# A change to a kernel

A Trainium2 kernel in raw Bass. Each change is traced through the code before it is run; then its result is given, and at the end why.

## The inputs

From the reference program:

~~~python
D_MODEL = 1024
BATCH = 1
SEQ = 256
DEPTH = 2
PL_DIM = 256
N_EVEN = (DEPTH + 1) // 2
N_ODD = DEPTH // 2
CONV_A_WIDTH = D_MODEL
CONV_A_KERNEL = 3
GDN_HEADS = 8
GDN_HEAD_DIM = 128
GDN_WIDTH = GDN_HEADS * GDN_HEAD_DIM
GDN_CONV_KERNEL = 4
GDN_CHUNK = 64
HGRN_HEAD_DIM = 128
HGRN_WIDTH = 2 * D_MODEL
HGRN_HEADS = HGRN_WIDTH // HGRN_HEAD_DIM
HGRN_CHUNK = 32
EVEN_IN = 4 * CONV_A_WIDTH + 4 * GDN_WIDTH + 2 * GDN_HEADS
EVEN_MIX = CONV_A_WIDTH + GDN_WIDTH
ODD_IN = 4 * HGRN_WIDTH
ODD_MIX = HGRN_WIDTH
DEEPNORM_ALPHA = (2.0 * DEPTH) ** 0.25
DEEPNORM_BETA = (8.0 * DEPTH) ** -0.25
NORM_EPS = 1e-5
DEPTH_2 = 1
HEAD_DIM = 64
N_HEADS = D_MODEL // HEAD_DIM
ML_HEADS = N_HEADS // 4
FOX_HEADS = (N_HEADS - ML_HEADS) // 2
MOBA_HEADS = N_HEADS - ML_HEADS - FOX_HEADS
FOX_W = FOX_HEADS * HEAD_DIM
ML_W = ML_HEADS * HEAD_DIM
MOBA_W = MOBA_HEADS * HEAD_DIM
Q_BLOCK = 128
ML_CHUNK = 64
ML_CONV = 4
MOBA_BLOCK = 256
MOBA_TOPK = 3
ALIBI_MAX = 8.0
EPS = 1e-6
def setup_inputs(seed=0):
    out = dict(first_inputs(seed))
    for name, value in second_inputs(seed + 1).items():
        if name != "x":
            out[name + "_2"] = value
    return out
def setup_inputs(seed=0):
    import zlib
    import numpy as np
    out = dict(_drawn_inputs(seed))
    spreads = {}
    factors = {'a_log': 2.791,
     'gdn_norm_g': 8.0,
     'lower_bounds': 8.0,
     'hgrn_norm_g': 8.0,
     'b_ada_2': 6.011,
     'norm1_g_2': 8.0,
     'norm2_g_2': 8.0,
     'fox_f_bias_2': 8.0,
     'fox_q_g_2': 8.0,
     'fox_k_g_2': 8.0,
     'ml_conv_b_2': 189.711,
     'ml_i_bias_2': 200.0,
     'ml_f_bias_2': 64.0,
     'ml_h_g_2': 58.32,
     'moba_q_g_2': 8.0,
     'moba_k_g_2': 8.0}
    for name, (base, spread) in spreads.items():
        noise = np.random.default_rng([zlib.crc32(name.encode()), seed]).standard_normal(out[name].shape)
        drawn = base * np.exp(spread * noise) if base else spread * noise
        out[name] = __import__('jax').numpy.asarray(drawn.astype(out[name].dtype))
    for name, factor in factors.items():
        out[name] = (out[name] * factor).astype(out[name].dtype)
    return out
~~~

## The kernel

This version passes the check below. Parts that the changes do not touch are left out, as marked.

~~~python
import math
from contextlib import ExitStack
import numpy as np
import concourse.bass as bass
from concourse import mybir
F32 = mybir.dt.float32
F32R = mybir.dt.float32r
U32 = mybir.dt.uint32
ALU = mybir.AluOpType
ACT = mybir.ActivationFunctionType
AX = mybir.AxisListType
P = 128
# ... lines 13 to 29 left out
FF = D_FF // P
FOX, ML, MOBA = 6, 4, 6
HD = 64
NEG = -1e30
SCALE64 = HD ** -0.5
SCALE128 = 128 ** -0.5
C_ID, C_TRIU, C_BD = 0, P, 2 * P
C_LVL = 3 * P
C_N = C_LVL + NL * P
NORM_AT = 10240
_SIZES = [("conv_b", 96), ("conv_a", 24), ("gdn_g", 1), ("hgrn_g", 1), ("lb", 32), ("n1", 8), ("n2", 8),
          ("mlw", 16), ("mlb", 4), ("mlg", 2), ("bada", 32), ("c", 8), ("foxq", 1), ("foxk", 1),
          ("mobaq", 1), ("mobak", 1), ("a_log", 8), ("dt", 8), ("gate_bias", 14)]
VC = {}
_at = 0
for _n, _s in _SIZES:
    VC[_n] = _at
    _at += _s
V_N = _at
QT = {"fq": 0, "fk": 3, "mq": 6, "mk": 8, "mo": 10, "bq": 12, "bk": 15}
N_QT = 18
A2_SC = N_QT * T + 10 * 3 * P + 2 * 10 * P + 2 * 2 * T
HEADS = FOX + ML + MOBA
TAIL_ADA = [[(0,), (1,)], [(8,), (9,)]]
WHOLE = ("ada", "pl")
MOD_ROW = [0, 0, 1, 1, None, None, 2, 2, 3, 3, None, None]
SQ_SLOTS = [(0, 1, 2), (0, 1, 3)]
NG = FOX + 2 * ML
class Step:
    def __init__(self, kind, args, engines, banks, slabs, readers, opens, read_in=None):
        self.kind, self.args, self.engines, self.banks = kind, args, engines, banks
        self.slabs, self.readers, self.opens = slabs, readers, opens
        self.name = (kind,) + args
        self.read_in = read_in or self.name
        self.late, self.until = 0, 0
def plan(stage):
    script, slabs = [], []
    ring, open_banks = [0], [()]
    def step(kind, *args, on, banks=(), slab=(), readers=None, opens=True, read_in=None):
        at = []
        for s in slab:
            if s not in slabs:
                slabs.append(s)
            at.append(slabs.index(s))
        if readers is None:
            readers = "".join(e for e in on if e in "SV")
        script.append(Step(kind, args, on, tuple(banks), at, readers, opens, read_in))
    def unit(kind, *args, on, slab=None, readers=None):
        step(kind, *args, on=on, banks=(4 + ring[0] % 4,), slab=(slab,) if slab else (), readers=readers)
        ring[0] += 1
    def unit_tokens(kind, *args, on, slab, parts, part, readers=None):
        if part == 0:
            ring[0] += ring[0] % 2
            open_banks[0] = (4 + ring[0] % 4, 5 + ring[0] % 4)
            ring[0] += 2
        last = part == parts - 1
        step(kind, *args, part, on=on if last else "T", banks=open_banks[0], slab=(slab + (part,),),
             readers=(readers if last else ""), opens=part == 0)
    def later(f, *args, **kw):
        return lambda: f(*args, **kw)
    def pair(name, g, on, readers=None):
        return [later(unit, name, g, p, on=on, slab=(name, g, p), readers=readers) for p in range(2)]
    def token_pair(name, *a, on, parts=2, readers=None):
        return [later(unit_tokens, name, *a, on=on, slab=(name,) + a, parts=parts, part=k, readers=readers)
                for k in range(parts)]
    def ada(i):
        def first():
            unit("ada", i, 0, on="T", slab=("ada", i, 0), readers="")
        def second():
            ring[0] -= 1
            step("ada", i, 1, on="TS", banks=(4 + ring[0] % 4,), slab=(("ada", i, 1),), opens=False)
            ring[0] += 1
            unit("adat", i, on="TV")
        return [lambda: (first(), second())]
    def interleave(chain, fill, late=0):
        chain = [c if isinstance(c, tuple) else (c, 1.0) for c in chain]
        fill = list(fill)
        rate, owed = len(fill) / sum(w for _, w in chain), 0.5
        filled = []
        def put():
            n = len(script)
            fill.pop(0)()
            filled.extend(script[n:])
        for c, w in chain:
            c()
            owed += rate * w
            while owed >= 1 and fill:
                put()
                owed -= 1
# ... lines 119 to 125 stand in the diff
                u()
        for n in range(2):
            step("pl", layer, n, on="TS", banks=(2 * n, 2 * n + 1), slab=[("pl", layer)])
        step("lna", layer, on="VS")
        for i in TAIL_ADA[layer][0]:
            ada(i)[0]()
        step("lnb", layer, on="V")
        for k in range(2):
            step("xt", 2 * layer, k, on="TSV", banks=(2 * k, 2 * k + 1))
        for n in range(2):
            for u in token_pair("gate", layer, n, on="TSV", readers="S"):
                u()
        for i in TAIL_ADA[layer][1]:
            ada(i)[0]()
        if layer == 0:
            for k in range(2):
                step("xt", 1, k, on="TSV", banks=(2 * k, 2 * k + 1))
    step("setup", on="SGV")
    step("xs", on="SV")
    for u in pair("k", 0, "TVS", readers="V"):
        u()
    step("ba", on="TV", banks=(0,))
    step("ba1", on="SV")
    step("ba2", on="SV")
    step("c1", on="SV")
    def conv(name, g):
        return pair(name, g, on="TVS", readers="V")
    def gdn(g):
        out = [later(step, "gt", g, on="G"),
               later(step, "gc", g, on="TVS", banks=(0, 1, 2)),
               later(step, "gc2", g, on="V"),
               later(step, "norm", "q", g, on="TSV", banks=(2, 3), readers="V"),
               later(step, "vtr", g, on="TV", banks=(0, 1)),
               later(step, "gk", g, on="TV", banks=(2,)),
               later(step, "gkk", g, on="TV", banks=(0, 1, 2, 3))]
        for i in range(NL):
            for c in range(NT):
                out.append((later(step, "gp", g, i, c, on="TV", banks=(c,)), 0.5 * c))
            for c in range(NT):
                out.append((later(step, "gu", g, i, c, on="TV",
                                  banks={0: (c,), NL - 1: (2 + c,)}.get(i, (c, 2 + c))), 1.0 * c))
        out += [later(step, "gv", g, 0, on="TS", banks=(0,)),
                later(step, "gs", g, on="TS", banks=(1,)),
                later(step, "gks", g, on="TV", banks=(2,)),
                later(step, "gv", g, 1, on="TS", banks=(3,)),
                later(step, "go", g, on="TS", banks=(0, 1)),
                later(step, "gr", g, on="TSV", banks=(2, 3), readers="V")]
        return out
    def norm_k(g):
        return later(step, "norm", "k", g, on="TSV", banks=(0, 1), readers="V")
    for u in conv("v", 0) + [norm_k(0)] + conv("q", 0):
        u()
    a = []
    for hf in range(2):
# ... lines 180 to 187 stand in the diff
    if stage == 0:
        return script, slabs
    def hgrn(g):
        out = []
        for i in range(NL):
            out.append((later(step, "hm", g, i, on="T", banks=(0, 1) if i % 2 else (2, 3), readers="V",
                              read_in=("hp", g, i)), 1.0))
            if i:
                out.append((later(step, "hp", g, i - 1, on="V"), 0.0))
            if i + 2 <= NL:
                out.append((later(step, "hx", g, i + 2, on="VS"), 0.0))
            out.append((later(step, "hy", g, i + 1, on="VG"), 0.0))
        more = g + 1 < HGRN_GROUPS
        out += [(later(step, "hp", g, NL - 1, on="V"), 0.0)]
        if more:
            out += [(later(step, "hf", g + 1, on="SV"), 0.0),
                    (later(step, "hx", g + 1, 0, on="VS"), 0.0)]
        out += [(later(step, "hc", g, on="TS", banks=(2,)), 0.7),
                (later(step, "ho", g, on="TS", banks=(0, 1)), 1.0)]
        if more:
            out += start(g + 1)[2:]
        out += [(later(step, "hr", g, on="TSV", banks=(2, 3), readers="V"), 1.0)]
        return out
    def start(g):
        return [(later(step, "hf", g, on="SV"), 1.0),
                (later(step, "hx", g, 0, on="VS"), 0.0),
                (later(step, "hd", g, on="TV", banks=(0, 1)), 1.0),
                (later(step, "hx", g, 1, on="VS"), 0.0),
                (later(step, "hy", g, 0, on="VG"), 0.0)]
    def gates(g):
        return pair("f", g, "TSV", readers="S") if g < HGRN_GROUPS else []
    def queries(g):
        return pair("q1", g, "TS") if g < HGRN_GROUPS else []
    def values(g):
        return token_pair("i", g, on="TS", readers="S")
    step("lb", on="VS")
    step("lb2", on="V")
    for u in gates(0) + queries(0):
        u()
# ... lines 227 to 233 stand in the diff
    if stage == 1:
        return script, slabs
    def feat(j):
        if j in (3, 4):
            unit("feat", j, on="TVS", slab=("feat", j), readers="V")
        else:
            unit("feat", j, on="TS", slab=("feat", j))
    step("rms", 0, on="S")
    for i in (4,):
        ada(i)[0]()
    step("rmsb", 0, on="V")
    for k in range(2):
        step("xt", 4, k, on="TSV", banks=(2 * k, 2 * k + 1))
    for c in range(NT):
        unit("gates", c, on="TV")
    feat(8)
    step("ga", on="VS")
    feat(0)
    step("gb", on="VS")
    feat(1)
    step("gd", on="V")
    step("gsp", on="GV")
    feat(2)
    step("qn", 0, on="TSV", banks=(0, 1, 2), readers="V")
    step("gcol", on="TV", banks=(3,))
    feat(3)
    step("grow", 0, on="TV", banks=(0, 1, 2))
    feat(4)
    step("grow", 1, on="TV", banks=(0, 1))
    feat(5)
    step("gm", on="VS")
    feat(6)
    feat(7)
    step("qn", 1, on="TSV", banks=(0, 1, 2), readers="V")
    step("mb", on="V")
    for n in range(2):
        for u in token_pair("val", n, on="TS", readers="S"):
            u()
    fill = ada(5)
    for n in range(HEADS + 2):
        if 1 <= n <= HEADS:
            step("ratio", n - 1, on="V")
        if n < HEADS:
            step("score", n, on="TV" if FOX <= n < FOX + ML else "TVS", banks=(n % 2,), readers="V")
        if n % 2 and fill:
            fill.pop(0)()
        if 1 <= n <= HEADS:
            step("turn", n - 1, on="TS", banks=(2,))
        if n >= 2:
            if n % 2 == 0:
                step("pv", n - 2, on="T", banks=(3,))
            else:
                step("pv", n - 2, on="TS" if FOX < n - 2 < FOX + ML else "TSV", banks=(3,), opens=False)
        if n == 14:
            step("mln", on="TSV", banks=(0,), readers="V")
    for n in range(2):
        for u in token_pair("out2", n, on="TV", readers="V"):
            u()
    step("mod", 1, on="V")
    step("rms", 1, on="S")
    for i in (10, 11):
        ada(i)[0]()
    step("rmsb", 1, on="V")
    for k in range(2):
        step("xt", 5, k, on="TSV", banks=(2 * k, 2 * k + 1))
    for j in range(FF):
        unit("ff", j, on="TSV", slab=("ff", j))
    for n in range(2):
        for u in token_pair("down", n, on="TV", parts=6, readers="V"):
            u()
    return script, slabs
def with_splits(script, slabs):
    use, last_use = [None] * len(slabs), [None] * len(slabs)
    for n, s in enumerate(script):
        for i in s.slabs:
            last_use[i] = n
            if use[i] is None:
                use[i] = n
    halved = [i for i, name in enumerate(slabs) if name[0] not in WHOLE]
    splits = []
    for k, i in enumerate(halved):
        before = 0 if k < LEAD else use[halved[k - LEAD]]
        before = max([before] + [last_use[j] + 1 for j in range(i - RAW_RING + 1) if j not in halved])
        splits.append((max(before, 1 + (k > 0)) - 0.5, Step("split", (k, i), "SV", (), [], "", True)))
    at = list(enumerate(script))
    by_place = lambda steps: [s for _, s in sorted(steps, key=lambda a: a[0])]
    behind = [(min(n + s.late, max(n, s.until - 0.75)), s) for n, s in at]
    order = {"T": script, "G": script, "S": by_place(splits + behind), "V": by_place(splits + behind)}
    order = {e: [s for s in steps if e in s.engines] for e, steps in order.items()}
    return by_place(splits + at), order, {i: k for k, i in enumerate(halved)}
STAGE = 2
def build(nc, wst, x_in, xt_in, pt_in, wba, wga, cst_in, msk_in, vec_in, lnrow, out):
    script, slabs = plan(STAGE)
    script, order, split_no = with_splits(script, slabs)
    where = {s.name: n for n, s in enumerate(script)}
    assert len(where) == len(script)
    counts = {e: {s.name: n + 1 for n, s in enumerate(steps)} for e, steps in order.items()}
    last_use = {}
    for n, s in enumerate(script):
# ... lines 333 to 335 left out
    with ctx:
# ... lines 337 to 347 left out
        def after(eng, engine, *name):
            assert engine in script[where[name]].engines, name
# ... lines 350 to 490 left out
        def bank_of(*name):
            return script[where[name]].banks[0]
# ... lines 493 to 501 left out
        conv_units = [s.name for s in script if s.kind in ("k", "q", "v")]
# ... lines 503 to 505 left out
        def _(sp):
            def slab(i):
                if i >= RAW_RING:
# ... lines 509 to 511 left out
                    else:
                        sp.wait_ge(done["T"], counts["T"][script[last_use[before]].name])
# ... lines 514 to 532 left out
        def _(pe):
            def mm(o, lhsT, rhs, start=True, stop=True):
                return pe.matmul(o, lhsT, rhs, start=start, stop=stop)
            def claim(step):
                n = where[step.name]
                for b in step.banks if step.opens else ():
                    before = [s for s in script[:n] if b in s.banks]
# ... lines 540 to 675 left out
            def t_out(step, layer, n, part):
# ... lines 677 to 679 left out
                else:
                    after(pe, "V", "hr", HGRN_GROUPS - 1)
# ... lines 682 to 733 left out
            def t_hd(step, g):
                after(pe, "S", "q1", g, 1)
                after(pe, "V", "hf", g)
# ... lines 737 to 767 left out
            def t_hr(step, g):
                after(pe, "S", "ho", g)
# ... lines 770 to 841 left out
            parts = {"ba": t_ba, "k": unit2, "q": unit2, "v": unit2, "zb": unit2, "ah": unit2, "ac": unit2,
                     "az": unit2, "ab": unit2, "gc": t_gc, "norm": t_norm, "vtr": t_vtr, "gk": t_gk, "gkk": t_gkk,
                     "gp": t_gp, "gu": t_gu, "gv": t_gv, "gs": t_gs, "gks": t_gks, "go": t_go, "gr": t_gr,
                     "out": t_out, "pl": t_pl, "xt": t_xt, "gate": t_gate, "f": unit1, "q1": unit1, "z1": unit1,
                     "i": t_i, "ada": t_ada, "adat": t_adat, "hd": t_hd, "hm": t_hm, "hc": t_hc, "ho": t_ho,
                     "hr": t_hr, "gates": t_gates, "feat": t_feat, "val": t_val, "qn": t_qn, "gcol": t_gcol,
# ... lines 848 to 855 left out
        def _(act):
# ... lines 857 to 868 left out
            def s_split(k, i):
                act.wait_ge(slab_loaded[i % RAW_RING], 16 * (i // RAW_RING + 1))
                if k >= SPLIT_RING:
                    act.wait_ge(done["T"], counts["T"][script[last_use[halved[k - SPLIT_RING]]].name])
# ... lines 873 to 939 left out
            def s_zb(g, p):
                after(act, "T", "zb", g, p)
                if g:
                    after(act, "V", "gr", 0)
                return fn(tiles(ZB, 2 * p, 2), PS[:, bank_of("zb", g, p), :], ACT.Silu)
            def s_ah(hf, p):
                after(act, "T", "ah", hf, p)
                if hf or p:
                    after(act, "V", "ac", *((hf, 0) if p else (0, 1)))
                return fn(AH, PS[:, bank_of("ah", hf, p), :], ACT.Copy)
            def s_az(hf, p):
                after(act, "T", "az", hf, p)
                if hf or p:
                    after(act, "V", "ab", *((hf, 0) if p else (0, 1)))
                return fn(AZ, PS[:, bank_of("az", hf, p), :], ACT.Silu)
# ... lines 955 to 958 left out
            def s_pl(layer, n):
                after(act, "T", "pl", layer, n)
                after(act, "V", *(("gr", 1) if layer == 0 else ("hr", HGRN_GROUPS - 1)))
# ... lines 962 to 989 left out
            def s_ada(i, part):
                after(act, "T", "ada", i, 1)
                before = [s for s in script[:where[("ada", i, 1)]] if s.kind == "adat"]
# ... lines 993 to 998 left out
            def s_f(g, p):
# ... lines 1000 to 1002 left out
                if g >= 1:
                    after(act, "V", "hf", g - 1)
                if g >= 2:
                    after(act, "V", "hr", g - 2)
# ... lines 1007 to 1010 left out
            def s_q1(g, p):
                after(act, "T", "q1", g, p)
                if g >= 2:
                    after(act, "V", "hr", g - 2)
                return fn(tiles(HQ, g % 2 * HG + 2 * p, 2), PS[:, bank_of("q1", g, p), :], ACT.Silu)
            def s_z1(g, p):
                after(act, "T", "z1", g, p)
                if g:
                    after(act, "V", "hr", g - 1)
                return fn(tiles(HZ, 2 * p, 2), PS[:, bank_of("z1", g, p), :], ACT.Silu)
# ... lines 1021 to 1040 left out
            def s_ho(g):
                after(act, "T", "ho", g)
# ... lines 1043 to 1045 left out
            def s_hr(g):
                after(act, "T", "hr", g)
# ... lines 1048 to 1118 left out
            parts = {"setup": s_setup, "c1": s_c1, "split": s_split, "xs": s_xs, "ba1": s_ba1, "ba2": s_ba2, "k": s_conv("k"),
                     "q": s_conv("q"), "v": s_conv("v"), "gc": s_gc, "norm": s_norm, "gv": s_gv, "gs": s_gs,
                     "go": s_go, "gr": s_gr, "zb": s_zb, "ah": s_ah, "az": s_az, "pl": s_pl, "xl": s_xl, "lna": s_lna,
                     "xt": s_xt, "gate": s_gate, "ada": s_ada, "lb": s_lb, "f": s_f, "q1": s_q1,
                     "z1": s_z1, "i": s_i, "hf": s_hf, "hx": s_hx, "hc": s_hc, "ho": s_ho,
                     "hr": s_hr, "rms": s_rms, "feat": s_feat, "qn": s_qn, "ga": s_ga, "gb": s_gb, "val": s_val,
# ... lines 1125 to 1133 left out
        def _(dve):
# ... lines 1135 to 1140 left out
            def conv(acc, src, weight, taps):
                for a in range(2):
                    last = ts(acc[:, a, :], src[:, a, :], weight(a, taps - 1), None, ALU.mult)
                for back in range(1, taps):
                    link(last)
                    for a in range(2):
                        last = stt(acc[:, a, back:T], src[:, a, 0:T - back], weight(a, taps - 1 - back),
                                   acc[:, a, back:T], ALU.mult, ALU.add)
                return last
# ... lines 1150 to 1206 left out
            def v_conv(kind, first):
                def part(g, p):
# ... lines 1209 to 1213 left out
                    return conv(two(CV[:, i % 2, :]), two(PS[:, bank_of(kind, g, p), :]),
# ... lines 1215 to 1271 left out
            def v_gr(g):
                after(dve, "S", "gr", g)
                after(dve, "S", "zb", g, 1)
                return gated(OT, RO, v("gdn_g"), flat(ZB), KC + g * HG)
            def v_ac(hf, p):
                after(dve, "T", "ac", hf, p)
                after(dve, "S", "ah", hf, p)
                link(tt(AH, AH, PS[:, bank_of("ac", hf, p), :], ALU.mult))
                return conv(two(AC), two(AH), lambda a, j: v("conv_a", (hf * HG + 2 * p + a) * 3 + j), 3)
            def v_ab(hf, p):
                after(dve, "T", "ab", hf, p)
                after(dve, "S", "az", hf, p)
                link(tt(AC, AC, PS[:, bank_of("ab", hf, p), :], ALU.mult))
                link(tt(AC, AC, AZ, ALU.mult))
                return split_y(AC, hf * HG + 2 * p, 2)
# ... lines 1287 to 1353 left out
            def v_hf(g):
                after(dve, "S", "hf", g)
# ... lines 1356 to 1361 left out
            def v_hd(g):
                after(dve, "T", "hd", g)
                if g:
                    after(dve, "T", "ho", g - 1)
# ... lines 1366 to 1395 left out
            def v_hp(g, i):
                after(dve, "T", "hm", g, i)
                return dve.copy_predicated(HA, rep(lvl[i].bitcast(U32), 8), heads8(script[where[("hm", g, i)]].banks[0]))
            def v_hr(g):
                after(dve, "S", "hr", g)
                after(dve, "S", "z1", g, 1)
# ... lines 1402 to 1413 left out
            def v_gates(c):
                after(dve, "T", "gates", c)
                return tt(GA[:, c, :], PS[:, bank_of("gates", c), 0:NG], v("gate_bias", 0, NG), ALU.add)
# ... lines 1417 to 1454 left out
            def v_feat(j):
                after(dve, "T", "feat", j)
                return conv(two(CV2[:, j % 2, :]), two(PS[:, bank_of("feat", j), :]),
# ... lines 1458 to 1530 left out
            parts = {"setup": v_setup, "split": v_split, "xs": v_xs, "wg": v_wg, "pv": v_pv, "ba": v_ba, "ba1": v_ba1, "ba2": v_ba2, "c1": v_c1, "k": v_conv("k", 8), "q": v_conv("q", 0),
# ... lines 1532 to 1534 left out
                     "adat": v_adat, "mod": v_mod, "lb": v_lb, "lb2": v_lb2, "f": v_f, "hf": v_hf, "hd": v_hd,
                     "hx": v_hx, "hy": v_hy, "hp": v_hp, "hr": v_hr, "rmsb": v_rmsb, "gates": v_gates,
# ... lines 1537 to 1548 left out
        def _(pool):
# ... lines 1550 to 1565 left out
            def g_hy(g, i):
# ... lines 1567 to 1569 left out
                elif g and i:
                    after(pool, "V", "hr", g - 1)
# ... lines 1572 to 1599 left out
def _slab(name, w):
    kind, a = name[0], name[1:]
    narrow = {"q": ("even", 4096), "k": ("even", 5120), "v": ("even", 6144), "zb": ("even", 7168),
              "ah": ("even", 0), "ac": ("even", 1024), "ab": ("even", 2048), "az": ("even", 3072),
              "q1": ("odd", 0), "f": ("odd", 2048), "z1": ("odd", 6144)}
    if kind in narrow:
# ... lines 1606 to 1608 left out
    elif kind in ("feat", "ff"):
# ... lines 1610 to 1677 left out
~~~

## The check

Each version is built for the chip and then run in the instruction-level simulator with its race detector on. The run must end, and the outputs must be finite and agree with the reference within bounds. A version can fail by a data race, a semaphore race, a deadlock, NaN or inf, wrong values, a read of memory that it has not written, or a refusal by the build. The simulator fills memory that was never written with NaN and refuses most reads of bytes that still belong to an earlier tile.

## Change 1, to the kernel above

~~~diff
--- before.py
+++ after.py
@@ -119,7 +119,8 @@
         while fill:
             put()
         for s in filled:
-            s.late, s.until = late, len(script)
+            if min(s.banks) >= 4:
+                s.late, s.until = late, len(script)
     def tail(layer):
         for n in range(2):
             for u in token_pair("out", layer, n, on="TV", parts=4, readers="V"):
@@ -180,8 +181,8 @@
         for p in range(2):
             a += [later(unit, name, hf, p, on=on, slab=(name, hf, p))
                   for name, on in (("ah", "TS"), ("ac", "TV"), ("az", "TS"), ("ab", "TV"))]
-    interleave(gdn(0), pair("zb", 0, "TS") + conv("k", 1) + conv("v", 1) + [norm_k(1)] + conv("q", 1) + a[:6])
-    interleave(gdn(1), pair("zb", 1, "TS") + a[6:])
+    interleave(late=3, chain=gdn(0), fill=pair("zb", 0, "TS") + conv("k", 1) + conv("v", 1) + [norm_k(1)] + conv("q", 1) + a[:6])
+    interleave(late=3,chain=gdn(1), fill=pair("zb", 1, "TS") + a[6:])
     step("wg", on="V")
     step("xl", on="S")
     tail(0)
@@ -227,7 +228,7 @@
     interleave(start(0), values(0))
     for g in range(HGRN_GROUPS):
         last = g == HGRN_GROUPS - 1
-        interleave(hgrn(g), gates(g + 1) + pair("z1", g, "TS") + queries(g + 1)
+        interleave(late=7,chain=hgrn(g), fill=gates(g + 1) + pair("z1", g, "TS") + queries(g + 1)
                    + (sum([ada(i) for i in (2, 3, 6, 7)], []) if last else values(g + 1)))
     step("mod", 0, on="V")
     tail(1)
~~~

### Trace

1. Diff, hunk by hunk.
 - `interleave`'s tail: `late`/`until` now go only to filled steps with `min(s.banks) >= 4`, the ring units in banks 4 to 7.
 - GDN: both calls get `late=3`; fills are `zb`, `k`, `v`, `norm`, `q`, `ah/ac/az/ab`.
 - HGRN: each group gets `late=7`; fills are `f`, `z1`, `q1`, `i`, or `ada` in the last group.
 No buffer, shape or instruction is new. Only the queue order of S and V changes.

2. What `late` does. `behind = [(min(n + s.late, max(n, s.until - 0.75)), s) ...]` feeds only `"S"` and `"V"`; `"T": script, "G": script` stay in script order. `counts` is built from the new `order`, so each named wait still names the right increment. Data ordering through `after` therefore survives. The question left is a cycle: T blocks on a delayed S step, while S has in front of it a step that needs a later T step.

3. First hunk, norm. `norm_k(1)` has banks (0, 1), so it stays at its place. Its input `k,1,1` lies at least three script places earlier (two `v` units lie between), so at `+3` it ties at worst, and the stable sort keeps the earlier script step first. That fill dependency keeps its order.

4. GDN fills, `late=3`. `zb`, `ah` and `az` are S evacuations of T units; the chain reads `zb` only in `v_gr`: `after(dve, "S", "zb", g, 1)`, far behind the first two fills. Bank reuse comes four units later, so an evacuation at `+3` still precedes the script place of the reusing unit. The `ab` chain keeps its relative order, since all its units shift alike, with `until` bounding the end. Nothing printed makes a cycle here; `claim`'s body is left out.

5. HGRN, `late=7`, group g=0. Does T need a delayed unit inside the same interleave? Yes: `start(g + 1)[2:]` puts `hd` of group 1 into the chain, and `t_hd` has `after(pe, "S", "q1", g, 1)`. So place `q1,1,1` by hand.
 NL's definition is left out; take 7, one mask per doubling up to P=128. Chain weights: seven `hm` at 1.0, `hc` 0.7, `ho` 1.0, `hd` 1.0, `hr` 1.0, the rest 0; sum 10.7. Fill is `f`x2, `z1`x2, `q1`x2, `i`x2 = 8; rate 0.7477, `owed` starts at 0.5.

6. Cumulative puts: after hm0 1.25 gives f0; hm2 2.74 gives f1; hm3 3.49 gives z1 p0; hm4 4.24 gives z1 p1; hm6 5.73 gives q1 p0; hc 6.26 gives q1 p1; ho 7.005 gives the first `i` part; hd 7.75 gives none; hr 8.5 gives the last `i` part.
 With `q1,1,1` at script place n: `ho` n+1, `i` part 0 n+2, `hd,1` n+3, `hx,1,1` n+4, `hy,1,0` n+5, `hr,0` n+6, `i` part 1 n+7, `until` = n+8.

7. Key of `q1,1,1` on S: min(n+7, max(n, n+7.25)) = n+7. `hr,0` is a chain step with `late` 0, on "TSV", key n+6. S thus reaches `hr,0` before `q1,1,1`.
 `s_hr(0)` opens with `after(act, "T", "hr", g)`. T's queue runs `hd,1` (n+3) before `hr,0` (n+6). `t_hd(1)` waits for S's `q1,1,1`. That S instruction is behind the blocked `s_hr(0)`.
 The cycle is S hr0 → T hr0 → T hd1 → S q1(1,1) → S hr0. It rests on printed waits and queue order only; timing cannot break it.

8. Dependence on NL. With 6, the rate is 8/9.7 and after `hc` the total is 6.03, so `q1` p1 again follows `hc`. With 5 it follows `ho`, and `until` still leaves it after `hr`. The cycle does not hang on that left-out constant.

9. Last group, briefly. The third `ada` lands between `hc` and `ho`; its S part moves behind `s_ho`, which waits for `T ho`. If `t_adat` (left out) waits for that S part, a second cycle stands there.

10. Weighing. No access loses its named wait, so a race is not indicated. The group-0 cycle is certain on every schedule, and values never reach the output. As forecast: the kernel hangs in the first HGRN group, with S at `hr,0` and T at `hd,1`.

Verdict before the run: it deadlocks (chance of passing: 4 in 100).

### Result

The version deadlocked.

~~~text
DeadlockException: Deadlock detected!
simulate(): machine quiescent with 7 timeline(s) still parked — deadlock:
  Core 0: PE waits for ACT, ACT waits for DVE, DVE waits for PE.
  Core 0: PE is stuck at I-3867 (EventSemaphore, just before kernel.py:536): scalar_done (Sem101) is 140 and must be >= 144. ACT I-8731 (Activation, kernel.py:1036) would add 1, but comes 1 instruction after I-8730, where ACT is stuck; 230 more instructions would add to it.
  Core 0: ACT is stuck at I-8730 (Activation, kernel.py:1035): vector_done (Sem102) is 205 and must be >= 207. DVE I-10736 (TensorTensor, kernel.py:1367) would add 1, but comes 1 instruction after I-10735, where DVE is stuck; 266 more instructions would add to it.
  Core 0: DVE is stuck at I-10735 (EventSemaphore, just before kernel.py:1367): tensor_done (Sem100) is 160 and must be >= 161. PE I-3875 (Matmult, kernel.py:536) would add 1, but comes 8 instructions after I-3867, where PE is stuck; 209 more instructions would add to it.
  Core 0: PL is stuck at I-12141 (EventSemaphore, just before kernel.py:1582): scalar_done (Sem101) is 140 and must be >= 141. ACT I-8731 (Activation, kernel.py:1036) would add 1, but comes 1 instruction after I-8730, where ACT is stuck; 230 more instructions would add to it.
  Core 0: SP is stuck at I-226 (DMACopy, kernel.py:516): vector_done (Sem102) is 205 and must be >= 210. DVE I-10736 (TensorTensor, kernel.py:1367) would add 1, but comes 1 instruction after I-10735, where DVE is stuck; 266 more instructions would add to it.
~~~

## Trying a fix

Step 7's cycle, met earlier: PE waits in `hd,1` for scalar 144, `q1,1,1`; ACT sits at count 141, likely `hx,1,1`, wanting vector 207; DVE, in `hd,1`, wants tensor 161. `q1` must keep its place; step 9's `ada`/`adat` are left in theirs too. The other ring units can stay late.

~~~diff
--- before.py
+++ after.py
@@ -120,5 +120,5 @@
             put()
         for s in filled:
-            if min(s.banks) >= 4:
+            if min(s.banks) >= 4 and s.kind not in ("q1", "ada", "adat"):
                 s.late, s.until = late, len(script)
     def tail(layer):
~~~

`q1,1,1` returns to key n, ahead of `hx,1,1` and `hr,0`, so `t_hd(1)` is released; `ada` and `adat` regain the order before the change. The units still late, `f`, `z1` and `i`, have their consumers and bank reuse behind their keys. Counts are rebuilt from the order. The GDN part ran before the hang without a reported fault. A race resting on unprinted same-queue order in later groups remains possible. Chance of passing: 88 in 100.

The patched version passed the check.

The pass confirms that the cycle through `q1,1,1` is gone and that the remaining delays are sound in the simulator; the patched version was not run on a chip. It cures the fault and gives up the delay of `q1`, `ada` and `adat`. "`q1` must keep its place" is too strong: a key below n+4 for `q1,1,1` suffices. "Step 7's cycle, met earlier" is inexact: the run met another cycle, through V, that shares the wait of `hd,1` for `q1,1,1`. The `ada` part rests on the left-out `t_adat`, and no run tested it alone.

## Why change 1 failed

Each engine takes its queue in order, and T stays in script order while `late` moves evacuations back on S and V. A delayed step must therefore stay ahead of every step in its queue that waits, directly or through other engines, for T work that needs it or is queued behind T work that does. The rule comes from the code's queues and named waits. Before the change `late` was 0. A chip would hang too: the Trainium skill's "Debugging Trainium Hangs" names unsatisfiable waits.

The trace in hindsight. The forecast was right, and the edge that decides it, T `hd,1` waiting for the displaced `q1,1,1`, is in steps 5 to 7.

Step 7's cycle stands in the queues and waits, but it is not the one that the run met. Its "S thus reaches `hr,0`" and "the blocked `s_hr(0)`" are false: S stops earlier, at `hx,1,1` (n+4, listed in step 6), and the message has ACT waiting for DVE, not PE. The cycle met is S `hx,1,1` → V `hx,1,1`, queued behind V `hd,1` → T `hd,1` → S `q1,1,1`, queued behind S `hx,1,1`. The bodies of the two `hx` parts are left out; the message's counts give that wait. Step 10's "with S at `hr,0`" is false likewise.

The puts in steps 6 and 8 recount correctly. Both GDN interleaves keep `late=3` in the patched version, which passed, so steps 3 and 4 hold. Step 5 guessed NL=7; the count of T steps done fits it. Step 9 rests on the left-out `t_adat` and was not tested: the first run hung before the last group, and the patched version no longer delays `ada`.

To carry over. When steps are delayed on some engines' queues only, list every step that now stands ahead of the delayed one there, and check whether any waits, directly or through further engines, for a step that needs the delayed one or is queued behind a step that does; take the earliest such step as the place of the hang.
